# A change to a kernel

A Trainium2 kernel in Tile. Each change is traced through the code before it is run; then its result is given, and at the end why.

## The inputs

From the reference program:

~~~python
D_MODEL = 1024
BATCH = 1
SEQ = 1024
DEPTH = 2
PE_DIM = 256
EPS = 1e-6
NEG = -1e30
F32 = jnp.float32
CHUNK = 128
RET_HEADS = 4
RET_DK = 128
RET_DV = 256
ML_HEADS = 4
ML_DK = 128
ML_DV = 256
ML_CONV = 4
ML_F_BIAS_LO = 3.0
ML_F_BIAS_HI = 6.0
AB_SIZES = (RET_HEADS * RET_DK, RET_HEADS * RET_DK, RET_HEADS * RET_DV, RET_HEADS * RET_DV,
            ML_HEADS * ML_DK, ML_HEADS * ML_DK, ML_HEADS * ML_DV, ML_HEADS, ML_HEADS,
            ML_HEADS * ML_DV, ML_HEADS * ML_DV)
AB_IN = sum(AB_SIZES)
AB_MIX = RET_HEADS * RET_DV + ML_HEADS * ML_DV
NSA_HEADS = 16
NSA_GROUPS = 4
NSA_HPG = NSA_HEADS // NSA_GROUPS
NSA_DH = 64
CMP_STRIDE = 16
CMP_LEN = 2 * CMP_STRIDE
CMP_HIDDEN = 128
SEL_BLOCK = 64
SEL_TOPN = 4
WINDOW = 512
Q_BLOCK = 64
NSA_W = NSA_HEADS * NSA_DH
NSA_KV = NSA_GROUPS * NSA_DH
S5_GROUPS = 32
S5_GROUP_CH = 16
S5_STATE = 64
S5_WIDTH = S5_GROUPS * S5_GROUP_CH
CD_IN = sum(CD_SIZES)
CD_MIX = NSA_W + S5_WIDTH
~~~

The reference program's inputs, by name, type and shape:

~~~text
x: float32 [1, 1024, 1024]
p: float32 [2, 1, 1024, 256]
norm_pre: float32 [2, 1024]
norm_post: float32 [2, 1024]
pe_proj: float32 [2, 256, 1024]
pe_gate: float32 [2, 1024, 1024]
ab_w_in: float32 [1, 1024, 7176]
ret_norm: float32 [1, 1024]
ml_conv_w: float32 [1, 4, 1024]
ml_conv_b: float32 [1, 1024]
ml_gate_b: float32 [1, 8]
ml_norm: float32 [1, 1024]
ab_w_out: float32 [1, 2048, 1024]
cd_w_in: float32 [1, 1024, 4656]
cmp_pos_k: float32 [1, 32, 64]
cmp_pos_v: float32 [1, 32, 64]
cmp_w1_k: float32 [1, 2048, 128]
cmp_w2_k: float32 [1, 128, 64]
cmp_w1_v: float32 [1, 2048, 128]
cmp_w2_v: float32 [1, 128, 64]
s5_a_re: float32 [1, 32, 64]
s5_a_im: float32 [1, 32, 64]
s5_log_dt: float32 [1, 32]
s5_b_re: float32 [1, 32, 64, 16]
s5_b_im: float32 [1, 32, 64, 16]
s5_c_re: float32 [1, 32, 16, 64]
s5_c_im: float32 [1, 32, 16, 64]
s5_d: float32 [1, 512]
s5_w_glu: float32 [1, 512, 1024]
cd_w_out: float32 [1, 1536, 1024]
~~~

## The kernel

This version passes the check below. Parts that the changes do not touch are left out, as marked.

~~~python
from contextlib import ExitStack
import numpy as np
import concourse.bass as bass
import concourse.tile as tile
from concourse import mybir
import concourse._compat as _compat
def _quiet(msg, *args, **kwargs):
    pass
_compat.warn_once_per_call_stack = _quiet
_compat.log.warn_once_per_call_stack = _quiet
FT = mybir.dt.float32
FR = mybir.dt.float32r
AF = mybir.ActivationFunctionType
OP = mybir.AluOpType
AX = mybir.AxisListType
PSUM = bass.MemoryType.PSUM
# ... lines 17 to 19 left out
NT = 8
# ... lines 21 to 23 left out
def shape_constants():
# ... lines 25 to 36 left out
    parts["dec"] = np.concatenate(
        [np.where(diff >= 0, np.exp(-(j[:, None] + 1) * lg[h]), 0.0) for h in range(4)], 1)
    parts["xi"] = np.concatenate(
        [np.broadcast_to(np.exp((j + 1) * lg[h]) * sc, (128, 128)) for h in range(4)], 1)
    q = np.arange(128)[:, None]
    c = np.arange(1024)[None, :]
    parts["scaus"] = np.where((c < 128) | (c - 128 <= q), 0.0, NEG)[:, :256]
    c = np.arange(640)[None, :]
    parts["wmask"] = np.where((c > q) & (c <= 512 + q), 0.0, NEG)
    tt = 128 * np.arange(8)[None, :, None] + q[:, :, None]
    jj = np.arange(64)[None, None, :]
    parts["kmask"] = np.where((tt >= 16 * jj + 31) & (jj < 63), 0.0, NEG).reshape(128, 512)
    nn = np.arange(16)[None, None, :]
    own = tt // 64
    parts["force"] = np.where((nn == 0) | (nn == own), -NEG, np.where(nn < own, 0.0, NEG)).reshape(128, 128)
    parts["late"] = np.broadcast_to(q >= 31, (128, 1)) * 1.0
    parts["fold"] = np.concatenate([np.eye(64), np.eye(64)], 0)
    def aug_keys(kpos):
        a = np.zeros((128, len(kpos)))
        for b in range(8):
            a[64 + b] = a[72 + b] = (kpos // 128 == b)
        a[80] = a[81] = np.where(kpos < 1024, kpos % 128, 0)
        return a
    parts["augk"] = aug_keys(np.arange(1024))
    parts["augc"] = aug_keys(16 * np.arange(64) + 31)
    def high(x):
        m, ex = np.frexp(x)
        return np.ldexp(np.rint(m * 4096), ex - 12)
    slope = (2.0 ** (-8.0 * np.arange(1, 17, dtype=np.float32) / np.float32(16))).astype(np.float32).astype(np.float64)
    aq = np.zeros((NA, 16, 8))
    for b in range(8):
        x = slope[:, None] * 128 * (b - np.arange(8))[None, :]
# ... lines 69 to 75 left out
    aq = np.repeat(aq, 128, axis=2)
    return np.concatenate(list(parts.values()), 1).astype(np.float32), lay, aq.astype(np.float32)
CONST, LAY, AUGQ = shape_constants()
def body(tc, A, out, dbg=None):
    nc = tc.nc
    v, s, g, t = nc.vector, nc.scalar, nc.gpsimd, nc.tensor
    ctx = ExitStack()
    def pool(name, bufs=1, **k):
        return ctx.enter_context(tc.tile_pool(name=name, bufs=bufs, **k))
    cst = pool("cst")
    dram = pool("dram", space=DRAM)
    wraw = pool("wraw", 2)
    wsp = pool("wsp", 6)
    sm = pool("sm", 4)
    px_ = ExitStack()
    psA = px_.enter_context(tc.tile_pool(name="psA", bufs=3, space=PSUM))
    psB = px_.enter_context(tc.tile_pool(name="psB", bufs=5, space=PSUM))
    NC0, DC0 = LAY["cmask"][0], LAY["dec"][0]
    CT = cst.tile([128, NC0], FT, name="consts")
    nc.sync.dma_start(CT, A["consts"][:, :NC0])
# ... lines 96 to 98 left out
    def const_load(p, name, bufs=1):
        o, n = LAY[name]
        x = p.tile([128, n], FT, name="c_" + name, tag="c_" + name, bufs=bufs)
        nc.scalar.dma_start(x, A["consts"][:, o:o + n])
# ... lines 103 to 113 left out
    def load_w(w, segs, kt0, nk=2, gain=None, wp=None):
        n = sum(b for _, b in segs)
        wp = wp or wsp
        gain = gain or pre.get(id(w))
        tiles = [pl.tile([128, 2, 512], dt, name=nm, tag=nm) for pl, dt, nm in ((wraw, FT, "raw"), (wp, FR, "whi"), (wp, FR, "wlo"))]
        if nk > 2:
            tiles = [x.rearrange("p a (b n) -> p (a b) n", n=1024 // nk) for x in tiles]
        raw, hi, lo = (x[:, :nk, :n] for x in tiles)
# ... lines 122 to 126 left out
        if gain is None:
            s.activation(hi, raw, AF.Copy)
            (v if wp is wsp else g).tensor_tensor(lo, raw, hi.bitcast(FT), op=OP.subtract)
        else:
            for k in range(nk):
                s.activation(hi[:, k], raw[:, k], AF.Copy, scale=gain(kt0 + k))
                v.scalar_tensor_tensor(lo[:, k], raw[:, k], gain(kt0 + k), hi[:, k].bitcast(FT),
                                       op0=OP.mult, op1=OP.subtract)
        return hi, lo
    def chunk(w, segs, nkt=8, kt0=0, gain=None, pack=True):
        if pack and sum(b for _, b in segs) <= 256:
# ... lines 138 to 140 left out
    def proj_tok(ps, uT, i, ck, n, c0=0, nkt=8, start=True, stop=True):
# ... lines 142 to 149 left out
    def proj_col(ps, uT, half, ck, c0, m=128, nkt=8):
# ... lines 151 to 158 left out
    def act_tiles(p, name):
        hi, lo = zip(*([p.tile([128, 8, 512], FR, name=f"{name}{a}{i}") for a in "hl"] for i in range(2)))
# ... lines 161 to 166 left out
        return (acc(hi), acc(lo)), hi, lo
    def transpose_split(x, i, hi, lo, nk=8, off=None):
        for k4 in range(0, nk, 4):
# ... lines 170 to 175 left out
            h_, l_ = hi[:, k4:k4 + n4, o], lo[:, k4:k4 + n4, o]
            s.activation(h_, ps3, AF.Copy)
            v.tensor_tensor(l_, ps3, h_.bitcast(FT), op=OP.subtract)
    def rstd_of(ms, n, scale, name):
        a = sm.tile([128, n], FT, name=name + "a", tag=name + "a")
        v.tensor_scalar(a, ms, scale, EPS, op0=OP.mult, op1=OP.add)
# ... lines 182 to 200 left out
    W0 = A["ab_w_in"][0]
    xin = A["x"][0]
    ph1 = ExitStack()
    ph2 = ExitStack()
    p1 = ph1.enter_context(tc.tile_pool(name="p1", bufs=1, side="right", reuse_waits="tile"))
    p2 = ph2.enter_context(tc.tile_pool(name="p2", bufs=2, reuse_waits="tile"))
    uT, uhi, ulo = act_tiles(p1, "u")
    W1 = A["cd_w_in"][0]
    gnp = cst.tile([128, 16], FT, name="gnp")
    gr = p2.tile([16, 128], FT, name="gr", tag="sh")
    nc.scalar.dma_start(gr, A["norm_pre"].rearrange("l (k p) -> (l k) p", p=128))
    ps = psB.tile([128, 512], FT, name="gnp", tag="psB")
# ... lines 213 to 227 left out
    def s5_prepare(e):
        p = e.enter_context(tc.tile_pool(name="s5p", bufs=1, reuse_waits="tile"))
        PI2 = 2.0 * np.pi
# ... lines 231 to 237 left out
        for k, src in enumerate((A["s5_a_re"][0], A["s5_a_im"][0])):
            for hf in range(2):
                nc.sync.dma_start(an[:, k, hf, :], src)
        nc.sync.dma_start(ld, row_ap(A["s5_log_dt"][0], 32))
        yield
        ps = psB.tile([128, 512], FT, name="anp", tag="psB")
# ... lines 244 to 255 left out
        q = p.tile(shp, FT, name="q5", tag="vt")
# ... lines 257 to 260 left out
        for dst, turn, add in ((pi, 0.0, 0.0), (pr, 0.25, float(np.pi / 2))):
# ... lines 262 to 278 left out
        def rotate(oc, os, xc, xs, yc, ys, tmp):
            tt(oc, xc, yc, OP.mult)
            tt(tmp, xs, ys, OP.mult)
            tt(oc, oc, tmp, OP.subtract)
# ... lines 283 to 285 left out
        def double(X, o, m, n):
            sh = [128, 32, m]
            q = p.tile([128, 32, 8], FT, name="dq", tag="vt")[:, :, :m]
# ... lines 289 to 310 left out
        tt(ci, ci, tq, OP.subtract)
        tt(ci, ci, l2, OP.mult)
        B, JB = p.tile([128, 32, 16], FT, name="B5"), p.tile([128, 32, 16], FT, name="JB")
        bre, bim = (A[n][0].rearrange("g p c -> p g c") for n in ("s5_b_re", "s5_b_im"))
# ... lines 315 to 327 left out
        tt(jb, jb, tb, OP.subtract)
        yield
        cc, jc = B, JB
        cre, cim = (A[n][0].rearrange("g c p -> (g c) p") for n in ("s5_c_re", "s5_c_im"))
        for m in range(4):
            for k, dst in enumerate((cc, jc)):
# ... lines 334 to 347 left out
        nc.gpsimd.dma_start(dcol, A["s5_d"][0].rearrange("(g c) -> c g", c=16))
# ... lines 349 to 351 left out
        for b in range(16):
# ... lines 353 to 361 left out
            vt = p.tile([128, 2, 8, 16], FT, name="vt", tag="vt")
            power(vt, 8, 1, bb, pr, jb, pi, OP.add)
# ... lines 364 to 379 left out
            for k in range(2):
                t.transpose(ps[:, k * 128:(k + 1) * 128], vt[:, k, :, :], ident)
            p4 = ps[:, :256].rearrange("p (q n) -> p q n", q=2)
            s.activation(MA, p4, AF.Copy)
# ... lines 384 to 387 left out
            s.activation(hs, ps[:16, :256].rearrange("p (q n) -> p q n", q=2), AF.Copy)
# ... lines 389 to 393 left out
    def decay(h):
        x = p2.tile([128, 2, 128], FT, name="dx", tag="dx")
        nc.sync.dma_start(x, bass.AP(tensor=A["consts"].tensor, offset=A["consts"][0, DC0 + h * 128].offset,
                                  ap=[[A["consts"].shape[1], 128], [512, 2], [1, 128]]))
        return x
    gL = [float((1.0 - 2.0 ** (-5.0 - h)) ** 128) for h in range(4)]
    def halve(hi, lo, src, eng=v):
        s.activation(hi, src, AF.Copy)
        eng.tensor_tensor(lo, src, hi.bitcast(FT), op=OP.subtract)
    def parts(name, shape, bufs=2):
        return [p2.tile(shape, FR, name=name + x, tag=name + x, bufs=bufs) for x in "hl"]
# ... lines 405 to 408 left out
    def gate_z(z_ps, dst):
        s.activation(dst, z_ps, AF.Tanh, scale=0.5)
# ... lines 411 to 427 left out
    def cell(c, scf, q, kz, vc, st, n, decay):
# ... lines 429 to 434 left out
        if c < NT - 1:
            kp = psB.tile([128, 512], FT, name="kvp", tag="psB")
            mm3(kp[:, :n], kz, vc, True, True)
            ns = p2.tile([128, 258], FT, name="state", tag="state")
            if st is None:
                s.activation(ns[:, :n], kp[:, :n], AF.Copy)
            else:
                v.scalar_tensor_tensor(ns[:, :n], st[:, :n], decay, kp[:, :n], op0=OP.mult, op1=OP.add)
            st = ns
# ... lines 444 to 446 left out
    def retention_head(h):
        kcols, vcols = [(h * 128, 128), (512 + h * 128, 128)], [(1024 + h * 256, 256), (2048 + h * 256, 256)]
        Z = []
        def z_in(i, ps):
# ... lines 451 to 453 left out
            for _ in range(1 if h or i in (3, 4) else 2 if i > 4 else 0):
                next(prep, None)
        if h == 0:
# ... lines 457 to 462 left out
            for i in range(NT):
                if i + 1 < NT:
                    norm_in(i + 1, X.pop(i + 1)[0])
# ... lines 466 to 474 left out
        for half in range(2):
            for m in range(2):
# ... lines 477 to 479 left out
                if m:
                    s.activation(kT[:, hs], ps, AF.Copy)
# ... lines 482 to 489 left out
        for c4 in range(0, NT, 4):
# ... lines 491 to 496 left out
            s.activation(kz[0], ps, AF.Copy, scale=zeta)
            v.scalar_tensor_tensor(kz[1], ps, zeta, kz[0].bitcast(FT), op0=OP.mult, op1=OP.subtract)
# ... lines 499 to 501 left out
            for cc in range(4):
# ... lines 503 to 510 left out
                s.activation(y[:, cc, :], yp[:, :256], AF.Copy)
# ... lines 512 to 516 left out
            for cc in range(4):
                v.tensor_scalar(y[:, cc, :], y[:, cc, :], mv[:, cc, 0:1], rr[:, cc:cc + 1], op0=OP.subtract, op1=OP.mult)
# ... lines 519 to 523 left out
    def mlstm_gates(ga):
# ... lines 525 to 531 left out
        v.scalar_tensor_tensor(gn[:, :, 32:36], f, 0.0, ab, op0=OP.min, op1=OP.subtract)
# ... lines 533 to 535 left out
        me = p2m.tile([128, S], FR, name="me", tag="me", bufs=1)
# ... lines 537 to 541 left out
        for c4 in range(0, NT, 4):
# ... lines 543 to 550 left out
            v.tensor_tensor(rt[0:4, k], ps[0:4, :], bc[0:4, k], op=OP.subtract)
# ... lines 552 to 566 left out
        v.tensor_tensor(sp, mp[:, :8], mx, op=OP.subtract)
# ... lines 568 to 570 left out
        v.tensor_tensor(er.rearrange("p (c n) -> p c n", c=8), mpb, m3, op=OP.subtract)
        s.activation(er, er, AF.Exp)
        for o, x in ((0, mr), (64, er)):
            s.activation(me[o:o + 4, :], x, AF.Copy)
            v.tensor_tensor(me[o + 32:o + 36, :], x, me[o:o + 4, :].bitcast(FT), op=OP.subtract)
        v.scalar_tensor_tensor(rt[64:68, :], bc[0:4, :], -1.0, mr, op0=OP.mult, op1=OP.subtract)
        v.tensor_tensor(rt[32:36, :].rearrange("p (c n) -> p c n", c=8),
                        rt[0:4, :].rearrange("p (c n) -> p c n", c=8),
                        mx[:, :, None].to_broadcast([4, 8, 128]), op=OP.subtract)
# ... lines 580 to 594 left out
        ps = psB.tile([128, 512], FT, name="spp", tag="psB")
# ... lines 596 to 612 left out
    def mlstm_keys(h):
        cA = chunk(W0, [(3072 + h * 128, 128), (3584 + h * 128, 128)])
        qk = []
        for m in range(2):
            xp = p2m.tile([128, 1028], FT, name="xp", tag="xp")
            g.memset(xp[:, :3], 0.0)
            for half in range(2):
                ps = psA.tile([128, 512], FT, name="pj", tag="psA")
                proj_col(ps, uT, half, cA, m * 128)
                s.activation(xp[:, 3 + half * 512:3 + (half + 1) * 512], ps, AF.Copy)
# ... lines 623 to 627 left out
            s.activation(xp[:, :S], acc, AF.Tanh, scale=0.5)
# ... lines 629 to 631 left out
    def mlstm_head(h, qk, V):
# ... lines 633 to 636 left out
        for c4 in range(0, NT, 4):
# ... lines 638 to 654 left out
            for c in range(4):
                x, w = ps[:, c * 128:(c + 1) * 128], wn[:, c4 + c, h:h + 1]
                s.activation(kz[0][:, c, :], x, AF.Copy, scale=w)
                v.scalar_tensor_tensor(kz[1][:, c, :], x, w, kz[0][:, c, :].bitcast(FT), op0=OP.mult, op1=OP.subtract)
            y = y_tile()
            dn = sm.tile([128, 4], FT, name="dn", tag="dn")
            for cc in range(4):
# ... lines 662 to 669 left out
                s.activation(y[:, cc, :], yp[:, :256], AF.Copy)
                s.activation(dn[:, cc:cc + 1], yp[:, 256:257], AF.Copy)
# ... lines 672 to 676 left out
        for i in range(NT):
# ... lines 678 to 683 left out
            s.activation(th, ps[:, :256], AF.Tanh, scale=0.5)
# ... lines 685 to 694 left out
            v.tensor_scalar(yc, yc, mv[:, 0:1], rr, op0=OP.subtract, op1=OP.mult)
# ... lines 696 to 704 left out
    e3 = ExitStack()
    prep = s5_prepare(e3)
    retention_head(0)
    with tc.issue_after(last_load[0].ins):
# ... lines 709 to 711 left out
        for o, n, x in ((0, 32, A["ml_conv_w"][0].rearrange("k (j p) -> (k j) p", p=128)),
                        (32, 8, A["ml_conv_b"][0].rearrange("(j p) -> j p", p=128)),
                        (40, 8, A["ret_norm"][0].rearrange("(j p) -> j p", p=128)),
                        (48, 8, A["ml_norm"][0].rearrange("(j p) -> j p", p=128))):
            nc.sync.dma_start(rows_[o:o + n, :], x)
        ps = psB.tile([128, 512], FT, name="colp", tag="psB")
# ... lines 718 to 721 left out
        nc.sync.dma_start(gb, row_ap(A["ml_gate_b"][0], 8))
    for h in range(1, 4):
        retention_head(h)
    for _ in prep:
        pass
    e3.close()
    ph2m = ExitStack()
    p2m = ph2m.enter_context(tc.tile_pool(name="p2m", bufs=2, reuse_waits="tile"))
    cmask = const_load(p2m, "cmask", 1)
    hs0 = p2m.tile([128, 1028], FT, name="hs0", tag="xp")[:, :512]
    nc.scalar.dma_start(hs0, A["consts"][:, LAY["hsel"][0]:LAY["hsel"][0] + 512])
    hsel = p2m.tile([128, 512], FR, name="hsel", tag="hsel", bufs=1)
    s.activation(hsel, hs0, AF.Copy)
# ... lines 735 to 741 left out
    ph1.close()
    ph2m.close()
    class Ext:
        def __init__(self, pools, pattern):
            self.p, self.pat, self.n = dict(pools, w=wsp), pattern, 0
        def next(self):
            self.n += 1
            return self.p[self.pat[(self.n - 1) % len(self.pat)]]
# ... lines 750 to 752 left out
    def local(hi, lo):
        return (lambda k, i=None: hi[:, k, :]), (lambda k, i=None: lo[:, k, :])
    def in_pairs(front, proj, after=None, order=tuple(range(NT))):
# ... lines 756 to 769 left out
    def split_tile(pw, x, nk=8, bufs=3):
        x2 = pw.tile([128, 2, 8, 128], FR, name="mhl", tag="thl", bufs=bufs)
        hi, lo = x2[:, 0], x2[:, 1]
        transpose_split(x, 0, hi, lo, nk)
        return hi, lo
    def out_stage(pw, src, w, kt0, ext, gain, sink, nkt=8, after=None):
        wq = square_weights(w, ext, gain, kt0, nkt)
        def front(i):
            mt = first_rows.pop(i, None)
# ... lines 779 to 797 left out
    def gate_stage(pw, layer, ext, src, dst, nxt=None, ppD=None, order=tuple(range(NT)), ph=None, late=(), early={}):
        wq = square_weights(A["pe_gate"][layer], ext)
        ph = ph or pw
        held = {}
# ... lines 802 to 806 left out
        def front(i):
# ... lines 808 to 817 left out
            if ppD is None:
                pt = pw.tile([128, 512], FT, name="pt", tag="th2", bufs=2)[:, :256]
                nc.scalar.dma_start(pt, A["p"][layer, 0, i * 128:(i + 1) * 128, :])
# ... lines 821 to 823 left out
                pTs[i] = pT = pw.tile([128, 2, 2, 128], FR, name="pT", tag="pT", bufs=2)
                ps = ps[:, :256].rearrange("p (k n) -> p k n", k=2)
                s.activation(pT[:, 0], ps, AF.Copy)
                v.tensor_tensor(pT[:, 1], ps, pT[:, 0].bitcast(FT), op=OP.subtract)
            return X
        def proj(i, hf, X):
# ... lines 830 to 833 left out
            if ppD is None:
                pT = pTs[i]
                pp = psB.tile([128, 512], FT, name="pp", tag="psB")
                if "wp" not in held:
                    held["wp"] = [[load_w(A["pe_proj"][layer], [(c, 512)], 0, 2, wp=ext.next())] for c in (0, 512)]
                proj_tok(pp, local(pT[:, 0], pT[:, 1]), i, held["wp"][hf], 512, nkt=2)
# ... lines 840 to 843 left out
            s.activation(th, ps, AF.Tanh, scale=0.5)
# ... lines 845 to 850 left out
        def turn(i):
            if i > 0:
                transpose_split(us.pop(i - 1), 0, nxt[0][(i - 1) // 4], nxt[1][(i - 1) // 4], off=((i - 1) % 4) * 128)
# ... lines 854 to 863 left out
    Wo = A["ab_w_out"][0]
    gain = lambda k: gn0[:, k:k + 1]
    e1 = ExitStack()
    pools = [e1.enter_context(tc.tile_pool(name=n, bufs=b, side="right", reuse_waits="tile"))
             for n, b in (("py", 1), ("wextb", 2), ("pr", 1), ("wexta", 2), ("pm", 2))]
    py_, xb_, pr_, xa_, pm_ = pools
    def sink_r(i, hf, ps):
        y = py_.tile([128, 512], FT, name="yr", tag="yr")
        s.activation(y, ps, AF.Copy)
        nc.sync.dma_start(yD[i * 128:(i + 1) * 128, hf * 512:(hf + 1) * 512], y)
    out_stage(pr_, mixR, Wo, 0, Ext(dict(a=xa_, b=xb_), "wwaabbww"), gain, sink_r)
    ph2.close()
    ph4, e2 = ExitStack(), ExitStack()
    xl_ = ph4.enter_context(tc.tile_pool(name="wextl", bufs=3, reuse_waits="tile"))
    xh_ = ph4.enter_context(tc.tile_pool(name="xh", bufs=3, reuse_waits="tile"))
    xm_ = e2.enter_context(tc.tile_pool(name="wextm", bufs=2, reuse_waits="tile"))
    pq = e2.enter_context(tc.tile_pool(name="pq", bufs=1, reuse_waits="tile"))
    gpost = pq.tile([128, D], FT, name="gpost")
    nc.sync.dma_start(gpost, row_ap(A["norm_post"][0], D))
# ... lines 883 to 892 left out
    def ahead(i):
# ... lines 894 to 896 left out
        if i == 6:
            hi, lo = (xl_.tile([128, 2, 512], FR, name=n, tag=n).rearrange("p a (b n) -> p (a b) n", n=128)
                      for n in ("whi", "wlo"))
            transpose_split(early[0], 0, hi, lo)
            early[0] = early[0], (hi, lo)
    out_stage(pr_, mixM, Wo, 8, Ext(dict(a=xa_, b=xb_, l=xl_, m=xm_), "mmllaabb"), gain, sink_m, after=ahead)
    e2.close()
    e1.close()
    ph3 = ExitStack()
    p3 = ph3.enter_context(tc.tile_pool(name="p3", bufs=1, side="right", reuse_waits="tile"))
    vh = p3.tile([128, 8, S], FR, name="vh")
    vl = p3.tile([128, 8, S], FR, name="vl")
# ... lines 909 to 918 left out
    with ExitStack() as e:
        pw = e.enter_context(tc.tile_pool(name="pw", bufs=1, reuse_waits="tile"))
        ext = Ext(dict(l=xl_, p=pw), "wwwwwwlllp")
        gate_stage(pw, 0, ext, hD[0], hD[1], (halves[0], halves[1]), ph=xh_, early=early)
    ph4.close()
    if dbg is not None and dbg["stop"] == "l0":
        nc.sync.dma_start(dbg["o"], hD[1])
        ph3.close()
        px_.close()
        ctx.close()
        return
    with tc.issue_after(last_load[0].ins):
        for x, y in ((akD, "augk"), (acD, "augc")):
            nc.sync.dma_start(x, A["consts"][64:64 + NA, LAY[y][0]:LAY[y][0] + LAY[y][1]])
        nc.sync.dma_start(aqD, A["augq"])
    LAST = [7, 6, 5, 0, 1, 2, 3, 4]
# ... lines 935 to 941 left out
    def nsa_projections(pd):
        for c in range(2):
            ck = chunk(W1, [(512 * c, 512)])
            for half in range(2):
                for m in range(4):
                    ps = pz[0][0].tile([128, 512], FT, name="pj", tag=pz[0][1])
                    proj_col(ps, uT, half, ck, m * 128)
                    qs = pd[0].tile([128, 2, 512], FR, name="qst", tag="st")
                    for b in range(2):
                        src = ps[b * 64:(b + 1) * 64, :]
                        s.activation(qs[0:64, b, :], src, AF.Copy, scale=0.125)
                        v.scalar_tensor_tensor(qs[64:128, b, :], src, 0.125, qs[0:64, b, :].bitcast(FT),
                                               op0=OP.mult, op1=OP.subtract)
# ... lines 955 to 958 left out
        for gg in range(4):
            for half in range(2):
                ps = pz[0][0].tile([128, 512], FT, name="pj", tag=pz[0][1])
                proj_col(ps, uT, half, ck, gg * 128)
                x = pd[0].tile([128, 2, 512], FR, name="kst", tag="st")
                s.activation(x[:, 0, :], ps, AF.Copy)
                v.tensor_tensor(x[:, 1, :], ps, x[:, 0, :].bitcast(FT), op=OP.subtract)
                nc.sync.dma_start(kD[gg, :, :, half * 512:(half + 1) * 512].rearrange("a p n -> p a n"), x.bitcast(FT))
                yield
        ck = [chunk(W1, [(1792, 256), (2560, 48)]), chunk(W1, [(2304, 256)])]
        for i in range(NT):
            vs = pd[0].tile([128, 2, 512], FR, name="vst", tag="st").rearrange("p a (b d) -> p (a b d)", d=64)
            vs = vs.rearrange("p (b a d) -> p b a d", a=2, d=64)
            for b, n in enumerate((304, 256)):
# ... lines 973 to 975 left out
                hi, lo = vs[:, 4 * b:4 * b + 4, 0, :], vs[:, 4 * b:4 * b + 4, 1, :]
                s.activation(hi, p3_, AF.Copy)
                v.tensor_tensor(lo, p3_, hi.bitcast(FT), op=OP.subtract)
                if b == 0:
                    gt = gates[0][:, i, :]
                    s.activation(gt, ps[:, 256:304], AF.Tanh, scale=0.5)
                    v.tensor_scalar(gt, gt, 1.0, 0.25, op0=OP.add, op1=OP.mult)
            nc.sync.dma_start(vD[i * 128:(i + 1) * 128], vs.bitcast(FT))
            yield
        for c in range(2):
            ck = chunk(W1, [(2608 + 512 * c, 512)])
            for half in range(2):
                for m in range(4):
                    ps = pz[0][0].tile([128, 512], FT, name="pj", tag=pz[0][1])
                    proj_col(ps, uT, half, ck, m * 128)
                    zt = pd[0].tile([128, 2, 512], FT, name="zt", tag="st")[:, 0]
                    s.activation(zt, ps, AF.Tanh, scale=0.5)
                    v.scalar_tensor_tensor(zt, zt, 1.0, ps, op0=OP.add, op1=OP.mult)
                    nc.sync.dma_start(zD[4 * c + m, :, half * 512:(half + 1) * 512], zt)
                    yield
    def group(gg):
        K = {}
        for b in (1, 0):
            kh = wsp.tile([128, 2, 512], FR, name="kh", tag="whi").rearrange("p a b -> p (a b)")
            kl = wsp.tile([128, 2, 512], FR, name="kl", tag="wlo").rearrange("p a b -> p (a b)")
            vt = wsp.tile([128, 2, 512], FR, name="vt", tag=("whi", "wlo")[b]).rearrange("p a (i d) -> p (a i) d", d=128)
            rows = slice(64 * b, 64 * b + 64)
            nc.sync.dma_start(kh[0:64].bitcast(FT), kD[gg, 0, rows, :])
            nc.sync.dma_start(kh[64:128].bitcast(FT), kD[gg, 0, rows, :])
            nc.sync.dma_start(kl[0:64].bitcast(FT), kD[gg, 1, rows, :])
            nc.sync.dma_start(kl[64:64 + NA].bitcast(FT), akD)
            nc.sync.dma_start(vt.bitcast(FT), vD[:, 4 * b + gg].rearrange("(i p) a d -> p i (a d)", p=128))
            K[b] = kh, kl, vt
        return K
    with ExitStack() as e:
        ed = ExitStack()
        pd = [ed.enter_context(tc.tile_pool(name="pd", bufs=3, reuse_waits="tile"))]
        e5 = ExitStack()
        ps5 = e5.enter_context(tc.tile_pool(name="ps5", bufs=1, reuse_waits="tile"))
        e4 = ExitStack()
        pb = e4.enter_context(tc.tile_pool(name="pb", bufs=2, reuse_waits="tile"))
        gen = nsa_projections(pd)
        ck = chunk(W1, [(3632, 512)])
        for m in range(4):
            for half in range(2):
                ps = psA.tile([128, 512], FT, name="pj", tag="psA")
                proj_col(ps, uT, half, ck, m * 128)
                us = pb.tile([128, 8, 64], FT, name="us", tag="us")
                s.activation(us, ps.rearrange("p (k l) -> p l k", l=8), AF.Copy)
                nc.sync.dma_start(uD[m * 128:(m + 1) * 128, :, half * 64:half * 64 + 64], us)
        for _ in range(8):
            next(gen)
        core = {}
        def group_rows(x, gq):
            return bass.AP(tensor=x.tensor, offset=x[gq * 16, 0, 0].offset, ap=[[128, 8], [1024, 16], [1, 128]])
        def core_in(b):
            M = pb.tile([128, 2, 640], FT, name="M", tag="M", bufs=3)
# ... lines 1033 to 1053 left out
            v.tensor_tensor(t1, t1, t2, op=OP.subtract)
# ... lines 1055 to 1066 left out
        def core_out(b):
            M, U, co = core.pop(b)
# ... lines 1069 to 1077 left out
        for b in range(17):
            if b < 16:
                core_in(b)
                next(gen)
            if b > 0:
                core_out(b - 1)
        e4.close()
        e4 = ExitStack()
        pb = e4.enter_context(tc.tile_pool(name="pg", bufs=2, reuse_waits="tile"))
        ck = chunk(W1, [(4144, 512)])
        for m in range(4):
            for half in range(2):
# ... lines 1090 to 1092 left out
                s.activation(z5, ps, AF.Tanh, scale=0.5)
# ... lines 1094 to 1097 left out
        e4.close()
        e5.close()
        ed.close()
        n1 = ctx.enter_context(tc.tile_pool(name="n1", bufs=1, reuse_waits="tile"))
        nq = ctx.enter_context(tc.tile_pool(name="nq", bufs=3, reuse_waits="tile"))
        pd[0] = e.enter_context(tc.tile_pool(name="pd2", bufs=3, side="right", reuse_waits="tile"))
# ... lines 1104 to 1106 left out
        kcH = n1.tile([128, 4, 64], FR, name="kcH")
        kcL = n1.tile([128, 4, 64], FR, name="kcL")
        vcT = n1.tile([128, 4, 128], FR, name="vcT")
        gts = gates[0] = n1.tile([128, 8, 48], FT, name="gts")
        ec = ExitStack()
        pc = ec.enter_context(tc.tile_pool(name="pc", bufs=1, reuse_waits="tile"))
# ... lines 1113 to 1115 left out
        for kv in range(2):
            ck = chunk(W1, [(1024 + 256 * kv, 256)])
            kx = [pc.tile([128, 8, 4, 66], FR, name="kx" + x, tag="kx" + x) for x in "hl"]
            for x in kx:
                g.memset(x[:, :, :, 64:66].bitcast(FT), 0.0)
            for m in range(2):
                for half in range(2):
                    ps = psA.tile([128, 512], FT, name="pj", tag="psA")
                    proj_col(ps, uT, half, ck, m * 128)
                    for b in range(2):
                        for odd in range(2):
                            src = ps[b * 64:(b + 1) * 64, odd::2].rearrange("p (j a) -> p a j", a=8)
                            h_, l_ = (x[64 * odd:64 * odd + 64, :, 2 * m + b, half * 32:half * 32 + 32] for x in kx)
                            s.activation(h_, src, AF.Copy)
                            v.tensor_tensor(l_, src, h_.bitcast(FT), op=OP.subtract)
            w1 = pc.tile([128, 16, 128], FT, name="cw1", tag="cw1")
            nc.sync.dma_start(w1, A[("cmp_w1_k", "cmp_w1_v")[kv]][0].rearrange("(a p) m -> p a m", p=128))
            pos = pc.tile([128, 16], FT, name="cpos", tag="cpos")
            pn = pc.tile([16, 128], FT, name="cposn", tag="cposn")
            nc.sync.dma_start(pn, A[("cmp_pos_k", "cmp_pos_v")[kv]][0].rearrange("(a l) d -> a (l d)", l=2))
# ... lines 1136 to 1139 left out
            nc.sync.dma_start(w2, A[("cmp_w2_k", "cmp_w2_v")[kv]][0])
            w1s = [pc.tile([128, 16, 128], FR, name="cw1" + x, tag="cw1" + x) for x in "hl"]
            s.activation(w1s[0], w1, AF.Copy)
            g.tensor_tensor(w1s[1], w1, w1s[0].bitcast(FT), op=OP.subtract)
# ... lines 1144 to 1158 left out
            hd = pc.tile([128, 4, 64], FT, name="chd", tag="chd")
            g.memset(hd, 0.0)
            s.activation(hd[:, :, 0:63], hp4[:, :, 0:63], AF.Gelu_apprx_tanh, bias=bs)
            ps = psB.tile([128, 512], FT, name="kcp", tag="psB")
            if kv == 0:
                mm(ps[:64, :256], w2, hd.rearrange("p g j -> p (g j)"), True, True)
                p3_ = ps[:64, :256].rearrange("p (g j) -> p g j", g=4)
                s.activation(kcH[0:64], p3_, AF.Copy)
                s.activation(kcH[64:128], p3_, AF.Copy)
                v.tensor_tensor(kcL[0:64], p3_, kcH[0:64].bitcast(FT), op=OP.subtract)
                for gg in range(4):
                    nc.sync.dma_start(kcL[64:64 + NA, gg, :].bitcast(FT), acD)
            else:
                for gg in range(4):
                    mm(ps[:63, gg * 64:(gg + 1) * 64], hd[:, gg, 0:63], w2, True, True)
                p3_ = ps[:63, :256].rearrange("p (g d) -> p g d", g=4)
                s.activation(vcT[:63, :, 0:64], p3_, AF.Copy)
                v.tensor_tensor(vcT[:63, :, 64:128], p3_, vcT[:63, :, 0:64].bitcast(FT), op=OP.subtract)
                s.activation(vcT[64:127], vcT[:63].bitcast(FT), AF.Copy)
        for _ in range(9):
            next(gen)
        ec.close()
        px_.close()
        nh = ctx.enter_context(tc.tile_pool(name="nh", bufs=2, reuse_waits="tile"))
        ep = ExitStack()
        pC = ep.enter_context(tc.tile_pool(name="pC", bufs=1, space=PSUM, reuse_waits="tile"))
        pS = ep.enter_context(tc.tile_pool(name="pS", bufs=2, space=PSUM, reuse_waits="tile"))
        pz[0] = pS, "sc"
        KA = 64 + NA
        units = [(0, i) for i in range(NT - 1, -1, -1)] + [(gg, i) for gg in range(1, 3) for i in range(NT)] + [(3, i) for i in LAST]
        def gate_of(gg, i):
            return gts[:, i, 12 * gg:12 * gg + 12].rearrange("p (h b) -> p b h", b=3)
        def head(gg, i):
            rows = slice(i * 128, (i + 1) * 128)
            q2 = nq.tile([128, 4, 128], FR, name="q2", tag="q2", bufs=2)
            q3 = nq.tile([128, 4, 128], FR, name="q3", tag="q3", bufs=2)
            nc.sync.dma_start(q2.bitcast(FT), qD[:, 4 * gg:4 * gg + 4, rows])
            nc.sync.dma_start(q3[0:64].bitcast(FT), qD[0:64, 4 * gg:4 * gg + 4, rows])
            nc.sync.dma_start(q3[64:KA].bitcast(FT), aqD[:, 4 * gg:4 * gg + 4, rows])
# ... lines 1198 to 1200 left out
            for h in range(4):
                mm(ps[:, h * 64:h * 64 + w], q2[:, h, :], kcH[:, gg, :w], True, False)
                mm(ps[:, h * 64:h * 64 + w], q3[:KA, h, :], kcL[:KA, gg, :w], False, True)
            sc = nh.tile([128, 4, 64], FT, name="scc", tag="scc")
            m4 = nh.tile([128, 4], FT, name="m4", tag="m4")
# ... lines 1206 to 1210 left out
            v.tensor_tensor(scw, scw, m4[:, :, None].to_broadcast([128, 4, w]), op=OP.subtract)
# ... lines 1212 to 1217 left out
            if i < 2:
                mg = scaus[:, 128 - 128 * i:]
            else:
                nb = 2 * (i + 1)
                ph = nh.tile([128, 64], FT, name="ph", tag="ph")
                v.tensor_reduce(ph[:, :w], scw.rearrange("p h j -> p j h"), axis=AX.X, op=OP.add)
                im = nh.tile([128, 24], FT, name="im", tag="im")
                g.memset(im[:, nb:], 2.0 * NEG)
                v.tensor_reduce(im[:, :nb], ph[:, :w].rearrange("p (n c) -> p n c", c=4), axis=AX.X, op=OP.add)
                v.tensor_tensor(im[:, 1:nb], im[:, 1:nb], ph[:, 3:w - 1:4], op=OP.add)
                v.tensor_tensor(im[:, :nb], im[:, :nb], force[:, i * 16:i * 16 + nb], op=OP.add)
                m8 = nh.tile([128, 8], FT, name="m8", tag="m8")
                v.max(m8, im)
                v.memset(m8[:, 4:8], 2.0 * NEG)
                i2 = nh.tile([128, 24], FT, name="i2", tag="i2")
                v.match_replace(i2, m8, im, -3.0 * NEG)
                v.tensor_scalar(i2[:, :nb], i2[:, :nb], -2.0 * NEG, NEG, op0=OP.is_lt, op1=OP.mult)
                mgt = nh.tile([128, S], FT, name="mg", tag="mg")
                mg = mgt[:, :64 * nb]
                mg3 = mg.rearrange("p (n c) -> p n c", c=64)
                g.tensor_copy(mg3[:, :nb - 2], i2[:, :nb - 2, None].to_broadcast([128, nb - 2, 64]))
                g.tensor_tensor(mg3[:, nb - 2:], i2[:, nb - 2:nb, None].to_broadcast([128, 2, 64]),
                                scaus[:, 128:].rearrange("p (n c) -> p n c", c=64), op=OP.add)
            sg = nh.tile([128, 4, 64], FT, name="sg", tag="sg", bufs=1)
            g.tensor_tensor(sg, sc, gate_of(gg, i)[:, 0, :, None].to_broadcast([128, 4, 64]), op=OP.mult)
            ps = pC.tile([128, 512], FT, name="ct", tag="pc")
            for h in range(4):
                t.transpose(ps[:64, h * 128:(h + 1) * 128], sg[:, h, :], ident)
            pc2 = nh.tile([128, 512], FR, name="cp", tag="cp")
# ... lines 1247 to 1275 stand in the diff
            mask = mask0 if b == 0 else wmask[:, 640 - nk:]
            cuts = [(0, nk)] if nk <= 512 else [(0, nk // 2), (nk // 2, nk)]
            P = []
            for h in range(4):
                pr = np_.tile([128, (S, 640)[b]], FT, name="pr", tag=f"pr{b}", bufs=(5, 4)[b])
                nm = nh.tile([128, 2], FT, name="nm", tag="nm", bufs=8)
                for c, (x, y) in enumerate(cuts):
                    ps = pS.tile([128, 512], FT, name="sc", tag="sc")
                    mm(ps[:, :y - x], q2[:, h, :], K[0][:, k0 + x:k0 + y], True, False)
                    pace[0] = mm(ps[:, :y - x], q3[:KA, h, :], K[1][:KA, k0 + x:k0 + y], False, True)
                    v.tensor_tensor_reduce(pr[:, x:y], ps[:, :y - x], mask[:, x:y], op0=OP.add, op1=OP.min, scale=-1.0,
                                           scalar=nm[:, 0:1] if c else 3e38, accum_out=nm[:, c:c + 1])
                c = len(cuts) - 1
                s.activation(pr[:, :nk], pr[:, :nk], AF.Exp, scale=-1.0, bias=nm[:, c:c + 1],
                             accum_out=sums[:, b, h:h + 1])
                P.append(pr)
            return P, k0, nk
        def scale(P, nk, b, sums, gv):
            cf = nh.tile([128, 4], FT, name="cf", tag="cf", bufs=4)
            v.reciprocal(cf, sums[:, b])
            v.tensor_tensor(cf, cf, gv[:, 1 + b], op=OP.mult)
            for h, eng in enumerate(("avga", "vgav")[1 - b]):
                if eng == "a":
# ... lines 1299 to 1304 stand in the diff
                ps = pT.tile([128, 512], FT, name="pt", tag="pt")
                for h in range(4):
                    t.transpose(ps[:, h * 128:(h + 1) * 128], P[h][:, k * 128:(k + 1) * 128], ident)
                hi, lo = split(128, ps, "pth", 3)
                vb = K[2][:, k0 // 128 + k, :]
                mm(acc, vb, hi, False, False)
                pace[0] = mm(acc, vb, lo, False, last and k == n - 1)
        def filler():
            def ftile(name="fin", tag="fin"):
                return pf.tile([128, 512], FT, name=name, tag=tag, bufs=4)
            def parts_of(x, hi, lo, eng):
                s.activation(hi, x, AF.Copy)
                eng.tensor_tensor(lo, x, hi.bitcast(FT), op=OP.subtract)
            def local_parts(x, nk, eng):
                hi = pf.tile([128, 4, 256], FR, name="fhi", tag="fhi")[:, :, :128]
                lo = pf.tile([128, 4, 256], FR, name="flo", tag="flo")[:, :, :128]
                parts_of(x, hi[:, :nk], lo[:, :nk], eng)
                return local(hi, lo)
            def turn(x, nk):
                ps = pF.tile([128, 512], FT, name="ft", tag="pf")
                for k in range(nk):
                    t.transpose(ps[:, k * 128:(k + 1) * 128], x[:, k * 128:(k + 1) * 128], ident)
                return local_parts(ps[:, :nk * 128].rearrange("p (k n) -> p k n", k=nk), nk, v)
            def product(T, ck, nk):
                ps = pF.tile([128, 512], FT, name="fp", tag="pf")
                proj_tok(ps, T, 0, ck, 512, nkt=nk)
                return ps
            def weights(w, kt0, nk):
                return [[load_w(w, [(hf * 512, 512)], kt0 + 2 * k, 2, wp=xf) for k in range(nk // 2)] for hf in range(2)]
            wg = weights(A["s5_w_glu"][0], 0, 4)
            for l0 in range(0, 8, 2):
                hi = pf.tile([128, 4, 256], FR, name="fhi", tag="fhi")
                lo = pf.tile([128, 4, 256], FR, name="flo", tag="flo")
                for j in range(2):
                    y = ftile().rearrange("p (a k) -> p a k", a=4)
                    nc.sync.dma_start(y, y5D[:, 7 - l0 - j, :].rearrange("(a p) k -> p a k", p=128))
                    parts_of(y, hi[:, :, j * 128:j * 128 + 128], lo[:, :, j * 128:j * 128 + 128], g)
                for m in range(4):
# ... lines 1343 to 1345 left out
                    ps = pF.tile([128, 2, 256], FT, name="gl", tag="pf")
                    for hf in range(2):
                        for k in range(4):
                            wh, wl = (x[:, k % 2, rows] for x in wg[hf][k // 2])
                            mm(ps[:, hf], wh, hi[:, k], k == 0, False)
                            mm(ps[:, hf], wh, lo[:, k], False, False)
                            mm(ps[:, hf], wl, hi[:, k], False, k == 3)
                    th = ftile("th", "fo")[:, :256]
                    s.activation(th, ps[:, 1], AF.Tanh, scale=0.5)
# ... lines 1355 to 1359 left out
            for src, w, kt0, nk, dst, add in ((None, W2, 8, 4, yD, False),
                                              (A["p"][1, 0], A["pe_proj"][1], 0, 2, ppD, False),
                                              (mixN, W2, 0, 4, yD, True),
                                              (mixN, W2, 4, 2, yD, True)):
                wq = weights(w, kt0, nk)
                for i in range(NT):
# ... lines 1366 to 1381 left out
                    for hf in range(2):
                        hs = slice(hf * 512, (hf + 1) * 512)
                        y = ftile("fy", "fo")
                        s.activation(y, product(T, wq[hf], nk), AF.Copy, scale=0.25 if src is None else 1.0)
# ... lines 1386 to 1391 left out
            wq = wlast[0] = [[load_w(W2, [(hf * 512, 512)], 6, 2)] for hf in range(2)]
            for i in LAST[:-NL]:
# ... lines 1394 to 1397 left out
                x = ready[3, i]
                y = [ftile("fy", "fo") for _ in range(2)]
                for hf in range(2):
                    nc.sync.dma_start(y[hf], yD[rows, hv[hf]])
                T = local_parts(x, 2, g)
                yield
                ms = sm.tile([128, 2], FT, name="ms2", tag="ms2")
                for hf in range(2):
                    v.tensor_tensor(y[hf], y[hf], product(T, wq[hf], 2), op=OP.add)
                    s.activation(ftile(), y[hf], AF.Square, accum_out=ms[:, hf:hf + 1])
                    yield
                v.tensor_tensor(ms[:, 0:1], ms[:, 0:1], ms[:, 1:2], op=OP.add)
                r = rstd_of(ms[:, 0:1], 1, 1.0 / D, "rs")
                for hf in range(2):
                    gp, x = ftile(), ftile()
                    nc.sync.dma_start(gp, row_ap(A["norm_post"][1][hv[hf]], 512))
                    nc.sync.dma_start(x, hD[1][rows, hv[hf]])
                    s.activation(y[hf], y[hf], AF.Copy, scale=r)
                    g.tensor_tensor(y[hf], y[hf], gp, op=OP.mult)
                    g.tensor_tensor(y[hf], y[hf], x, op=OP.add)
                    nc.sync.dma_start(hD[2][rows, hv[hf]], y[hf])
# ... lines 1419 to 1425 stand in the diff
            credit[0] += share[gg] * n / 66
            while credit[0] > 0.99:
                credit[0] -= 1
                with tc.issue_after(pace[0].ins), tc.high_priority(offset=FOFF):
                    next(fill, None)
        FOFF = -1000
        for n, (gg, i) in enumerate(units):
            rows = slice(i * 128, (i + 1) * 128)
            zt = n2.tile([128, 2, 128], FT, name="zn", tag="zn", bufs=3)
            nc.sync.dma_start(zt, zD[2 * gg:2 * gg + 2, :, rows].rearrange("a p k -> p a k"))
            if n % 8 == 2 and gg < 3:
# ... lines 1437 to 1452 stand in the diff
            step(gg, nw / 2)
            values(K[0], *Ps, acc, True)
            step(gg, ns / 2)
            a4 = acc.rearrange("p (a b k) -> p a b k", a=2, b=2)
            oc = n2.tile([128, 2, 128], FT, name="oc", tag="oc", bufs=1)
            ob = n2.tile([128, 2, 128], FT, name="ob", tag="ob", bufs=1)
            lo_, up = slice(0, 64), slice(64, 128)
            for b, here, there in ((0, lo_, up), (1, up, lo_)):
                s.activation(oc[here], a4[there, :, b], AF.Copy)
                v.tensor_tensor(ob[here], a4[here, :, b], oc[here], op=OP.add)
            (g if n + 1 < len(units) else v).tensor_tensor(zt, zt, ob, op=OP.mult)
            if gg < 3 or i in LAST[-NL:]:
                nc.sync.dma_start(mixN[2 * gg:2 * gg + 2, :, rows].rearrange("a p k -> p a k"), zt)
            ready[gg, i] = zt
        for _ in fill:
            pass
    ep.close()
    qx_ = ExitStack()
    psB = qx_.enter_context(tc.tile_pool(name="psB2", bufs=5, space=PSUM, reuse_waits="tile"))
    psA = qx_.enter_context(tc.tile_pool(name="psA2", bufs=3, space=PSUM, reuse_waits="tile"))
    with ExitStack() as e:
        pw = e.enter_context(tc.tile_pool(name="pw4", bufs=1, reuse_waits="tile"))
        def late_tile(i, y):
# ... lines 1476 to 1481 left out
            nc.sync.dma_start(gp, row_ap(A["norm_post"][1], D))
            T = pw.tile([128, 2, 8, 128], FR, name="mhl", tag="thl", bufs=4)[:, :, :2]
# ... lines 1484 to 1496 left out
        gate_stage(pw, 1, ext1, hD[2], out if out is not None else dbg["o"], ppD=ppD, order=[7, 6, 5, 0, 1, 2, 4, 3],
                   late={i: late_tile for i in LAST[-NL:]})
    qx_.close()
    ctx.close()
_INS = {
# ... lines 1502 to 1508 left out
    "s5_w_glu": (1, 512, 1024), "cd_w_out": (1, 1536, 1024),
}
def kernel(**inputs):
# ... lines 1512 to 1515 left out
    arrays, A = {}, {}
    fixed = {"consts": CONST, "augq": AUGQ}
    for name, shape in list(_INS.items()) + [(k, c.shape) for k, c in fixed.items()]:
        a = fixed[name] if name in fixed else np.ascontiguousarray(inputs[name])
        assert tuple(a.shape) == tuple(shape)
        arrays[f"in_{name}_dram"] = a
        A[name] = nc.dram_tensor(f"in_{name}_dram", a.shape, mybir.dt.from_np(a.dtype), kind="ExternalInput").ap()
    out = nc.dram_tensor("out_0_dram", (1, S, D), mybir.dt.float32, kind="ExternalOutput").ap()
    with _tile.TileContext(nc, schedule_with_timeline_sim=True) as tc:
        body(tc, A, out[0])
    r = _run(nc, [arrays], core_ids=[0])
    return r.results[0]["out_0_dram"]
~~~

## The check

Each version is built for the chip and then run in the instruction-level simulator with its race detector on. The run must end, and the outputs must be finite and agree with the reference within bounds. A version can fail by a data race, a semaphore race, a deadlock, NaN or inf, wrong values, a read of memory that it has not written, or a refusal by the build. The simulator fills memory that was never written with NaN and refuses most reads of bytes that still belong to an earlier tile. Tile gives a tile its slot at its first write; tiles of one tag take their slots in the order in which the code first writes them, while other ready work may be reordered; a deadlock over slots is found when the kernel is built.

## Change 1, to the kernel above

~~~diff
--- before.py
+++ after.py
@@ -1247,29 +1247,8 @@
             s.activation(pc2[0:64], ps[:64], AF.Copy)
             v.tensor_tensor(pc2[64:128], ps[:64], pc2[0:64].bitcast(FT), op=OP.subtract)
             return q2, q3, pc2, mg
-        hs_ = {}
-        for n, _ in enumerate(gen):
-            if n in (3, 8):
-                hs_[len(hs_)] = head(*units[len(hs_)])
-            if n == 11:
-                KV = {0: group(0)}
-    ph3.close()
-    xf = ctx.enter_context(tc.tile_pool(name="wextf", bufs=4, side="right", reuse_waits="tile"))
-    W2 = A["cd_w_out"][0]
-    ext1 = Ext(dict(x=xf), "xxwxwwxw")
-    with ExitStack() as e:
-        np_ = e.enter_context(tc.tile_pool(name="np", bufs=2, reuse_waits="tile"))
-        n2 = e.enter_context(tc.tile_pool(name="n2", bufs=2, reuse_waits="tile"))
-        pT = e.enter_context(tc.tile_pool(name="pT", bufs=3, space=PSUM, reuse_waits="tile"))
-        pV = e.enter_context(tc.tile_pool(name="pV", bufs=1, space=PSUM, reuse_waits="tile"))
-        pF = e.enter_context(tc.tile_pool(name="pF", bufs=1, space=PSUM, reuse_waits="tile"))
-        pf = e.enter_context(tc.tile_pool(name="pf", bufs=1, side="right", reuse_waits="tile"))
-        def split(dst_shape, ps, tag, bufs):
-            hi = n2.tile([128, 512], FR, name=tag + "h", tag=tag + "h", bufs=bufs)
-            lo = n2.tile([128, 512], FR, name=tag + "l", tag=tag + "l", bufs=bufs)
-            s.activation(hi[:dst_shape], ps[:dst_shape], AF.Copy)
-            v.tensor_tensor(lo[:dst_shape], ps[:dst_shape], hi[:dst_shape].bitcast(FT), op=OP.subtract)
-            return hi, lo
+        np_ = ep.enter_context(tc.tile_pool(name="np", bufs=2, reuse_waits="tile"))
+        pace = [None]
         def scores(K, q2, q3, i, b, mask0, sums):
             nk = 128 * (i + 1) if b == 0 else 128 * min(i + 1, 5)
             k0 = 128 * (i + 1) - nk
@@ -1299,6 +1278,37 @@
                     s.activation(P[h][:, :nk], P[h][:, :nk], AF.Copy, scale=cf[:, h:h + 1])
                 else:
                     (v if eng == "v" else g).tensor_scalar(P[h][:, :nk], P[h][:, :nk], cf[:, h:h + 1], None, op0=OP.mult)
+        def probabilities(K, hd, u, b, sums):
+            gg, i = u
+            P = scores(K[b], hd[0], hd[1], i, b, hd[3], sums)
+            scale(P[0], P[2], b, sums, gate_of(gg, i))
+            return P
+        hs_, first = {}, {}
+        for n, _ in enumerate(gen):
+            if n in (2, 7):
+                hs_[len(hs_)] = head(*units[len(hs_)])
+            if n == 10:
+                KV = {0: group(0)}
+            if n in (12, 13):
+                if not first:
+                    sums0 = nh.tile([128, 2, 4], FT, name="sums", tag="sums")
+                first[13 - n] = probabilities(KV[0], hs_[0], units[0], 13 - n, sums0)
+    ph3.close()
+    xf = ctx.enter_context(tc.tile_pool(name="wextf", bufs=4, side="right", reuse_waits="tile"))
+    W2 = A["cd_w_out"][0]
+    ext1 = Ext(dict(x=xf), "xxwxwwxw")
+    with ExitStack() as e:
+        n2 = e.enter_context(tc.tile_pool(name="n2", bufs=2, reuse_waits="tile"))
+        pT = e.enter_context(tc.tile_pool(name="pT", bufs=3, space=PSUM, reuse_waits="tile"))
+        pV = e.enter_context(tc.tile_pool(name="pV", bufs=1, space=PSUM, reuse_waits="tile"))
+        pF = e.enter_context(tc.tile_pool(name="pF", bufs=1, space=PSUM, reuse_waits="tile"))
+        pf = e.enter_context(tc.tile_pool(name="pf", bufs=1, side="right", reuse_waits="tile"))
+        def split(dst_shape, ps, tag, bufs):
+            hi = n2.tile([128, 512], FR, name=tag + "h", tag=tag + "h", bufs=bufs)
+            lo = n2.tile([128, 512], FR, name=tag + "l", tag=tag + "l", bufs=bufs)
+            s.activation(hi[:dst_shape], ps[:dst_shape], AF.Copy)
+            v.tensor_tensor(lo[:dst_shape], ps[:dst_shape], hi[:dst_shape].bitcast(FT), op=OP.subtract)
+            return hi, lo
         def values(K, P, k0, nk, acc, last):
             n = nk // 128
             for k in range(n):
@@ -1419,7 +1429,7 @@
                 yield
         wlast = [None]
         fill = filler()
-        credit, pace = [0.0], [None]
+        credit = [0.0]
         share = {0: 30, 1: 26, 2: 20, 3: 64}
         ready = {}
         def step(gg, n):
@@ -1437,16 +1447,18 @@
                 KV[gg + 1] = group(gg + 1)
             if n + 1 < len(units) and n + 1 not in hs_:
                 hs_[n + 1] = head(*units[n + 1])
-            q2, q3, pc2, mg = hs_.pop(n)
-            sums = nh.tile([128, 2, 4], FT, name="sums", tag="sums")
-            K, gv = KV[gg], gate_of(gg, i)
+            hd = hs_.pop(n)
+            pc2 = hd[2]
+            K = KV[gg]
             nw, ns = min(i + 1, 5), i + 1
-            Pw = scores(K[1], q2, q3, i, 1, None, sums)
-            scale(Pw[0], Pw[2], 1, sums, gv)
-            step(gg, nw / 2)
-            Ps = scores(K[0], q2, q3, i, 0, mg, sums)
-            scale(Ps[0], Ps[2], 0, sums, gv)
-            step(gg, ns / 2)
+            if n == 0:
+                Pw, Ps = first[1], first[0]
+            else:
+                sums = nh.tile([128, 2, 4], FT, name="sums", tag="sums")
+                Pw = probabilities(K, hd, (gg, i), 1, sums)
+                step(gg, nw / 2)
+                Ps = probabilities(K, hd, (gg, i), 0, sums)
+                step(gg, ns / 2)
             acc = pV.tile([128, 512], FT, name="av", tag="av")
             mm(acc, vcT[:, gg, :], pc2, True, False)
             values(K[1], *Pw, acc, False)
~~~

### Trace

1. The diff, hunk by hunk.
- Hunk 1 removes the old drain loop over `gen` (heads at n = 3, 8; `group(0)` at 11). It moves pools `n2`, `pT`, `pV`, `pF`, `pf` and `split` lower, opens `np` in `ep` before `ph3.close()`, and creates `pace` early.
- Hunk 2 adds `probabilities` and a new drain loop: heads at n = 2, 7; `group(0)` at 10; unit 0's probabilities at 12 (b=1) and 13 (b=0), with one `sums0`. Tags touched: `sc` (PSUM, 2 slots), `pr0`, `pr1`, `nm`, `cf`, `sums`, and the `whi`/`wlo` reads of K.
- Hunk 3 drops the later `pace`.
- Hunk 4 makes unit 0 take `first[1], first[0]` without the two `step` calls there; other units call `probabilities`.

2. Names and operands.
`probabilities` calls `scores(K[b], hd[0], hd[1], i, b, hd[3], sums)`. `head` returns `q2, q3, pc2, mg`, so `hd[3]` is the mask and `hd[2]` is `pc2`. `scores` returns `P, k0, nk`, and `*Pw` spreads it into `values(K[1], *Pw, acc, False)` as before. For b=1 the mask argument is unused, because `wmask` is taken. `scale(P[0], P[2], b, ...)` receives the tile list and nk. Operands are unchanged, so this closes.

3. `pace` and `sums0`.
`scores` writes `pace[0]` during the drain, and `step` first runs for n=0 after hunk 4, when `pace[0]` is set. `sums0[:, b]` is written by each head's `accum_out` before `v.reciprocal(cf, sums[:, b])` reads that b. No unwritten bytes are read here.

4. PSUM banks.
During the drain, pC (1) and pS (2) are open. `scores` uses only `pS`, so `pT`, `pV`, `pF` not being open yet does no harm. Afterwards 1+2+3+1+1 = 8 banks, as before. Closed.

5. Slots of `np` and the heads.
`pr1` has 4 buffers and `pr0` has 5; unit 0 takes 4 of each and `values` at n=0 releases them. `q2` and `mg` have two slots for units 0 and 1; unit 2's head comes at n=1, after unit 0's reads are emitted. No blockage comes from these tags.

6. Space, roughly.
`np` (5·4096 + 4·2560 = 30720 bytes) is now live beside `vh`, `vl` (2·32768) and `pd2` (12288): 108544 bytes. In the later phase `wextf` (32768), `pf` (about 24 KiB), `n2` (about 17 KiB) and `np` come to about 103 KiB. The new peak is some 3 KiB above that one. The total cannot be formed, since `cst` sizes and lines 909 to 918 are left out, so this stays an open minor risk.

7. How many trips does the drain loop make?
`nsa_projections` yields 16 for q (c, half, m; its yield is in left-out lines), 8 for k, 8 for v and 16 for z: 48. Consumed earlier: `range(8)`, 16 in the b loop, `range(9)`: 33. The check on this is `gates[0]`: it is assigned after the first 24, and the v part, which reads it, starts at item 25, so q+k = 24 fits. The 9 then cover 8 v and z item 1. The loop therefore has n = 0 to 14, carrying z items 2 to 16, unless left-out lines advance `gen`. At n=12 and n=13 the indices exist, so `first` gets both keys.

8. Which weights are live then?
Each c of the z part does `ck = chunk(W1, [(2608 + 512 * c, 512)])`. With 512 columns, `load_w` has nk=2, since its tile is `[128, 2, 512]`; 8 k-tiles need 4 `whi` and 4 `wlo` out of `wsp`, which has 6 of each. Items 1 to 8 are c=0 (ending at n=6); items 9 to 16 are c=1 (n=7 to n=14). So c=1's 4+4 tiles are read by every `proj_col` up to n=14, the item with half=1, m=3. Each `proj_col` covers all 8 k-tiles, so none of the four is released before n=14's matmuls.

9. What does `group(0)` at n=10 take?
The order is b=1 then b=0; `vt` has `tag=("whi", "wlo")[b]`.
- `wlo` order: `kl` of b=1, `vt` of b=1, `kl` of b=0.
- `whi` order: `kh` of b=1, `kh` of b=0, `vt` of b=0.
With c=0 released, 2 slots of each tag are free. On `wlo` they go to `kl`(b=1) and `vt`(b=1). The third, `kl`(b=0), must wait for a c=1 tile, hence for the matmuls of n=14. In the old code nothing read K until the drain loop was over, so that wait was harmless.

10. Does a reader now stand ahead of n=14?
At n=12, b=1 uses `kh`, `kl` of b=1, both in free slots: it runs. The window scores have nk=640, two cuts, so 8 `sc` tiles are used and released.
At n=13, b=0 with i=7: nk=1024, cuts (0,512), (512,1024), four heads, so 8 `sc` tiles. Each one has
`mm(ps[:, :y - x], q2[:, h, :], K[0][:, k0 + x:k0 + y], True, False)`
then `mm(ps[:, :y - x], q3[:KA, h, :], K[1][:KA, ...], False, True)`. `K[1]` here is `kl`(b=0). The first matmul can run; the second needs the DMAs into `kl`(b=0). The tile is released only after `v.tensor_tensor_reduce` reads the finished sum.

11. Can n=14 get past those scores?
Its output is `pz[0][0].tile(..., tag=pz[0][1])`, and `pz[0] = pS, "sc"`: the same tag with 2 slots. It comes after the 8 tiles of n=13 in code, and first writes within a tag follow code order. Reordering other ready work does not let it overtake. So the first two `sc` tiles wait for `kl`(b=0); `kl`(b=0) waits for a `wlo` slot; that slot waits for the matmuls of n=14; and those wait for an `sc` slot behind the b=0 scores. The cycle is closed.

12. Could the cycle be avoided?
If a left-out line had advanced `gen` once more, the last item would fall at n=13 and precede the scores. The printed counts (8, 16, 9 against 48) give 15 trips, and no printed line takes another. Nothing else printed releases a `wlo` slot between n=10 and n=14.

13. Weighing.
The slot cycle holds on every schedule and would be met when the kernel is built. The space margin is only possible and unformable. The forecast is a deadlock over slots: `wlo` for `kl`(b=0) against `sc` for the last z projection.

Verdict before the run: it deadlocks (chance of passing: 12 in 100).

### Result

The version deadlocked.

~~~text
DeadlockException: Deadlock detected!
Tile q2_14149 (needed by I-14151, InstDMACopy from kernel.py::1195) is waiting for a slot of tag 'q2' (without tag= or offset=, a tile's tag is its name) of pool 'nq' (bufs=2); all of that tag's slots are held by q2_13276, q2_13502.
Tile q3_14150 (needed by I-14152, InstDMACopy from kernel.py::1196) is waiting for a slot of tag 'q3' (without tag= or offset=, a tile's tag is its name) of pool 'nq' (bufs=2); all of that tag's slots are held by q3_13277, q3_13503.
Tile kl_13648 (needed by I-13652, InstDMACopy from kernel.py::1005) is waiting for a slot of tag 'wlo' of pool 'wsp' (bufs=6); all of that tag's slots are held by kl_13640, vt_13641, wlo_13443, wlo_13451, wlo_13459, wlo_13467.
Tile vt_13649 (needed by I-13654, InstDMACopy from kernel.py::1007) is waiting for a slot of tag 'whi' of pool 'wsp' (bufs=6); all of that tag's slots are held by kh_13639, kh_13647, whi_13442, whi_13450, whi_13458, whi_13466.
Tile raw_13965 (needed by I-13968, InstDMACopy from kernel.py::124) is waiting for a slot of tag 'raw' (without tag= or offset=, a tile's tag is its name) of pool 'wraw' (bufs=2); all of that tag's slots are held by raw_13953, raw_13959.
Tile scc_15144 (needed by I-15146, InstMemset from kernel.py::1208) is waiting for a slot of tag 'scc' (without tag= or offset=, a tile's tag is its name) of pool 'nh' (bufs=2); all of that tag's slots are held by scc_14163, scc_14678.
Tile im_15156 (needed by I-15157, InstMemset from kernel.py::1225) is waiting for a slot of tag 'im' (without tag= or offset=, a tile's tag is its name) of pool 'nh' (bufs=2); all of that tag's slots are held by im_14175, im_14690.
Tile av_14408 (needed by I-14409, InstMatmult from kernel.py::112) is waiting for a slot of tag 'av' (without tag= or offset=, a tile's tag is its name) of pool 'pV' (bufs=1); all of that tag's slots are held by av_13896.
[cut]
~~~

## Trying a fix

Steps 9 to 11 found it: `kl_13648`, `kl` of b=0, lacks a `wlo` slot because `wlo_13443`, `wlo_13451`, `wlo_13459` and `wlo_13467` stay held until n=14, behind the n=13 scores in `sc`. The cure tried here lets those scores follow the last projection. The message is cut.

~~~diff
--- before.py
+++ after.py
@@ -1290,8 +1290,8 @@
             if n == 10:
                 KV = {0: group(0)}
-            if n in (12, 13):
-                if not first:
-                    sums0 = nh.tile([128, 2, 4], FT, name="sums", tag="sums")
-                first[13 - n] = probabilities(KV[0], hs_[0], units[0], 13 - n, sums0)
+            if n == 12:
+                sums0 = nh.tile([128, 2, 4], FT, name="sums", tag="sums")
+                first[1] = probabilities(KV[0], hs_[0], units[0], 1, sums0)
+        first[0] = probabilities(KV[0], hs_[0], units[0], 0, sums0)
     ph3.close()
     xf = ctx.enter_context(tc.tile_pool(name="wextf", bufs=4, side="right", reuse_waits="tile"))
~~~

The last projection now takes its `sc` tile before the b=0 scores, so its matmuls can free `wlo` and `whi` for `group(0)`. The b=1 scores at n=12 read only `kh` and `kl` already in slots. Pool sizes stay the same. Unit 0 still skips two `step` calls, about 3 filler items (30·6.5/66), so a late reader of a `zn` tile is a remaining risk, as is the uncounted space total. Passing is likely. Chance of passing: 80 in 100.

The patched version passed the check.

The run confirms the cure: with the b=0 scores emitted after the last z projection, the version builds and its values pass; the patched version was not run on a chip. It gives up one overlap of the change: those scores no longer stand before the last projection, though they still precede `ph3.close()`. The forecast's doubts about `zn` and the space total did not come true in this build.

## Why change 1 failed

The check above states that a tile gets its slot at its first write and that tiles of one tag are first written in code order. A slot is free only once the last use of its earlier tile is over, so a reader may stand ahead of the work that frees the slot its operand needs only if that work does not in turn wait for the reader. Here the b=0 scores held both `sc` slots while they waited for `kl`, and the last z projection, which alone could free a `wlo` slot, needed an `sc` slot behind them. The `sc` wait is not among the printed lines of the message; it follows from the code.

Before the change K was read only after the drain loop, so the same wait for a slot was harmless.

On a chip. The build stops while the instructions are being ordered, so no program exists and nothing reaches a chip.

The trace in hindsight. Steps 8 to 11 decided it, and they hold. The message confirms the slot holders of step 9 for both tags; the `sc` link of step 11 is not among its printed waits, but the patched version, which alters only the place of the b=0 scores, passes. Step 7 rested partly on left-out yields of the q part, supported by its count; the patch does not depend on the exact number of trips after n=12. The space doubt of step 6 is settled by the patched version, which keeps the same pools and sizes.

To carry over. When a consumer is moved earlier into a loop that still holds pool slots, list the first writes per tag in code order, count the free slots at that trip, and check that no tile the consumer needs waits on a slot released only by later work that itself waits behind the consumer, as it did here over the slots of another tag.
